# A change to a kernel

A Trainium2 kernel in Tile. Each change is traced through the code before it is run; then its result is given, and at the end why.

## The inputs

From the reference program:

~~~python
D_MODEL = 2048
BATCH = 1
SEQ = 512
DEPTH = 2
D_MIX = D_MODEL
CONV_W = D_MIX // 4
CONV_K = 3
SB_HEADS = 8
SB_HD = 128
SB_W = SB_HEADS * SB_HD
SB_BLOCK = 128
GLA_HEADS = 4
GLA_W = D_MIX - CONV_W - SB_W
GLA_DV = GLA_W // GLA_HEADS
GLA_DK = GLA_DV // 2
GLA_LR = 16
GLA_TAU = 16.0
GLA_CHUNK = 64
EPS = 1e-6
IN_SPLITS = (CONV_W,) * 4 + (SB_W,) * 4 + (GLA_HEADS * GLA_DK,) * 2 + (GLA_W,) * 2 + (GLA_LR,)
N_IN = sum(IN_SPLITS)
kernel_name = "hybrid_conv_stickbreak_gla_parallel"
_drawn_inputs = setup_inputs
def setup_inputs(seed: int = 0) -> dict:
    key = jax.random.key(seed)
    ks = jax.random.split(key, 12)
    f32 = jnp.float32
    n = lambda k, shape: jax.random.normal(k, shape, f32)
    x = n(ks[0], (BATCH, SEQ, D_MODEL))
    norm_g = 1.0 + 0.02 * n(ks[1], (DEPTH, D_MODEL))
    w_in = n(ks[2], (DEPTH, D_MODEL, N_IN)) * D_MODEL ** -0.5
    conv_w = n(ks[3], (DEPTH, CONV_K, CONV_W)) * CONV_K ** -0.5
    conv_b = 0.02 * n(ks[4], (DEPTH, CONV_W))
    sb_qn_g = 1.0 + 0.02 * n(ks[5], (DEPTH, SB_HD))
    sb_kn_g = 1.0 + 0.02 * n(ks[6], (DEPTH, SB_HD))
    gla_w_up = n(ks[7], (DEPTH, GLA_LR, GLA_HEADS * GLA_DK)) * GLA_LR ** -0.5
    gla_b_up = 0.02 * n(ks[8], (DEPTH, GLA_HEADS * GLA_DK))
    gla_on_g = 1.0 + 0.02 * n(ks[9], (DEPTH, GLA_DV))
    w_out = n(ks[10], (DEPTH, D_MIX, D_MODEL)) * (D_MIX ** -0.5) * 0.5
    return {"x": x, "norm_g": norm_g, "w_in": w_in, "conv_w": conv_w, "conv_b": conv_b,
            "sb_qn_g": sb_qn_g, "sb_kn_g": sb_kn_g, "gla_w_up": gla_w_up, "gla_b_up": gla_b_up,
            "gla_on_g": gla_on_g, "w_out": w_out}
def setup_inputs(seed=0):
    import zlib
    import numpy as np
    out = dict(_drawn_inputs(seed))
    spreads = {}
    factors = {'norm_g': 4.135,
     'conv_b': 26.472,
     'sb_qn_g': 35.278,
     'sb_kn_g': 35.661,
     'gla_b_up': 63.602,
     'gla_on_g': 64.0}
    for name, (base, spread) in spreads.items():
        noise = np.random.default_rng([zlib.crc32(name.encode()), seed]).standard_normal(out[name].shape)
        drawn = base * np.exp(spread * noise) if base else spread * noise
        out[name] = __import__('jax').numpy.asarray(drawn.astype(out[name].dtype))
    for name, factor in factors.items():
        out[name] = (out[name] * factor).astype(out[name].dtype)
    return out
~~~

## The kernel

This version passes the check below. Parts that the changes do not touch are left out, as marked.

~~~python
import concourse.bass as bass
import concourse.tile as tile
from concourse import bass_isa, mybir
from concourse._compat import with_exitstack
F32 = mybir.dt.float32
F16 = mybir.dt.float16
BF16 = mybir.dt.bfloat16
I32 = mybir.dt.int32
U8 = mybir.dt.uint8
AF = mybir.ActivationFunctionType
ALU = mybir.AluOpType
AX = mybir.AxisListType
LNEXP = "natural_log_exp_and_others"
PSUM = bass.MemoryType.PSUM
DRAM = bass.MemoryType.DRAM
P = 128
EPS = 1e-6
TAU = 16.0
XBITS = 7.0
RED = bass_isa.ReduceOp
MAGIC = 12582912.0
CV_H, CV_B, CV_C, CV_G = 0, 512, 1024, 1536
SB_Q, SB_K, SB_V, SB_G = 2048, 3072, 4096, 5120
GL_Q, GL_K, GL_V, GL_G, GL_LR = 6144, 6400, 6656, 7168, 7680
CHUNKS = ((((3, 0), (2, 512)), (3, 2)), (((0, 0), (1, 128)), (0, 1)))
SEVEN = {"gla": (), "conv0": (1,), "sb": (1,2,3), "conv1": (0,), "out": (2, 3, 4, 5, 6)}
@with_exitstack
def hybrid_trunk(ctx, tc, x, norm_g, w_in, conv_w, conv_b, sb_qn_g, sb_kn_g,
                 gla_w_up, gla_b_up, gla_on_g, w_out, out):
    nc = tc.nc
    V, S, G, T = nc.vector, nc.scalar, nc.gpsimd, nc.tensor
    depth, D = norm_g.shape
    seq = x.shape[1]
    KT = D // P
    NT = seq // P
    HK = KT // 2
    GW = 256
    LR = 16
    GX = GW + LR
    QK4 = HK // 2
    WT = QK4 * GX
    NG = D // GW
    const = ctx.enter_context(tc.tile_pool(name="const", bufs=1))
    stage = ctx.enter_context(tc.tile_pool(name="stage", bufs=4))
    wpool = ctx.enter_context(tc.tile_pool(name="wpool", bufs=6))
    big = ctx.enter_context(tc.tile_pool(name="big", bufs=2))
    work = ctx.enter_context(tc.tile_pool(name="work", bufs=2))
    small = ctx.enter_context(tc.tile_pool(name="small", bufs=2))
    psp = ctx.enter_context(tc.tile_pool(name="psp", bufs=3, space=PSUM))
    psz = ctx.enter_context(tc.tile_pool(name="psz", bufs=2, space=PSUM))
    psm = ctx.enter_context(tc.tile_pool(name="psm", bufs=1, space=PSUM))
    dram = ctx.enter_context(tc.tile_pool(name="dram", bufs=1, space=DRAM))
    uid = [0]
    def nm(s):
        uid[0] += 1
        return f"{s}_{uid[0]}"
    def sm(n, tag, bufs=None):
        return small.tile([P, n], F32, tag=tag, name=nm(tag), bufs=bufs)
    def wk(shape, tag, bufs=None, dt=F32):
        return work.tile(shape, dt, tag=tag, name=nm(tag), bufs=bufs)
    def newbig(tag, shape, dt):
        return big.tile(shape, dt, tag="big", name=nm(tag))
    def bank(pool, tag):
        return pool.tile([P, 512], F32, tag=tag, name=nm("ps" + tag))
    def bank2():
        return psz.tile([P, 2, 512], F32, tag="z", name=nm("psz"))
    S.preload_act_table_set(LNEXP)
    xin = x.rearrange("b s d -> (b s) d")
    xs = dram.tile([seq, D], F32, tag="xs", name="xs")
    mixd = dram.tile([KT, P, seq], F32, tag="mixd", name="mixd")
    xt = [newbig("x", [P, 2, D], F32) for _ in range(2)]
    def xload(t):
        nc.sync.dma_start(xt[t // 2][:, t % 2, :], xin[t * P:(t + 1) * P, :])
    grow = wk([4, D // 4], "e")
    nc.sync.dma_start(grow, norm_g[0].rearrange("(r c) -> r c", r=4))
    ngr = const.tile([P, depth, KT], F32, tag="ngr", name="ngr")
# ... lines 77 to 80 left out
    ones = const.tile([P, 1], F32, tag="ones", name="ones")
    V.memset(ones, 1.0)
    epst = const.tile([P, 1], F32, tag="epst", name="epst")
# ... lines 84 to 92 left out
    ident = const.tile([P, P], F32, tag="ident", name="ident")
    V.tensor_scalar(ident, colno, pno, None, ALU.is_equal)
    LEV = [64, 32, 16, 8, 4, 2, 1, 0]
    masks = const.tile([P, len(LEV), P], U8, tag="masks", name="masks")
    def make_masks():
        bits = wk([P, 2, P], "e", dt=I32)
        V.tensor_copy(bits[:, 0, :], colno)
        V.tensor_copy(bits[:, 1, :], pno.to_broadcast([P, P]))
        V.tensor_tensor(bits[:, 0, :], bits[:, 0, :], bits[:, 1, :], ALU.bitwise_xor)
        far = bits[:, 1, :].bitcast(F32)
        V.tensor_copy(far, bits[:, 0, :])
        V.tensor_scalar(bits[:, 1, :], bits[:, 1, :], 0x7F800000, None, ALU.bitwise_and)
        for li, h in enumerate(LEV):
            V.tensor_scalar(masks[:, li, :], far, float(h), None, ALU.is_equal)
    avg = const.tile([P, 1], F32, tag="avg", name="avg")
    G.memset(avg, 1.0 / P)
    HT = P // 2
    def gains(l):
        gb = [wk([P, D // 2], "g") for _ in range(2)]
        for h in range(2):
            S.dma_start(gb[h], norm_g[l, h * (D // 2):(h + 1) * (D // 2)].partition_broadcast(P))
        return gb
    NP = depth * (12 + 4 + 1 + 1 + 2 + 1)
# ... lines 116 to 130 left out
    par = const.tile([P, NP], F32, tag="par", name="par")
    def pcol(k, i):
        return par[:, base[k] + i:base[k] + i + 1]
    def allmax(src, n, tag):
        gm = sm(n, tag + "gm")
        G.partition_all_reduce(gm, src, P, RED.absmax)
        return gm
    def pow2(dst, m, lift, tag):
        c = sm(dst.shape[-1], tag + "pc")
        V.tensor_scalar(c, m, 2.0 ** -90, None, ALU.max)
        V.tensor_scalar(c.bitcast(I32), c.bitcast(I32), 0x7F800000, None, ALU.bitwise_and)
        V.tensor_scalar(dst, c, 2.0 ** lift, None, ALU.mult)
    def rsqrt(dst, src, scale, n, tag):
        r0 = sm(n, tag + "r0")
        S.activation(r0, src, AF.Ln, scale=scale, bias=epst)
        S.activation(r0, r0, AF.Exp, scale=-0.5)
        m = sm(n, tag + "rm")
        V.tensor_scalar(m, src, scale, EPS, ALU.mult, ALU.add)
        t = sm(n, tag + "rt")
        V.scalar_tensor_tensor(t, r0, -0.5, r0, ALU.mult, ALU.mult)
        V.tensor_tensor(t, t, m, ALU.mult)
        V.scalar_tensor_tensor(dst, t, 1.5, r0, ALU.add, ALU.mult)
    identb = const.tile([P, P], BF16, tag="identb", name="identb")
# ... lines 154 to 156 left out
    def gain_bits(i):
        S.activation(g3[:, i, :], grow, AF.Copy)
        if i < 2:
            V.tensor_tensor(grow, grow, g3[:, i, :], ALU.subtract)
    gps_ = [bank2(), bank2()]
    def spread(h):
        for a in range(2):
            r = 2 * h + a
            for i in range(3):
                T.matmul(gps_[h][:, a, :], identb[:4, r:r + 1].to_broadcast([4, P]), g3[:, i, :], start=i == 0,
                         stop=i == 2)
    def gain_copy(h):
        gb.append(wk([P, D // 2], "g"))
        S.activation(gb[h], gps_[h].rearrange("p a c -> p (a c)"), AF.Copy)
    xun = const.tile([P, depth], F32, tag="xun", name="xun")
    kg = const.tile([P, depth, P], F32, tag="kg", name="kg")
    zun = const.tile([P, depth], F32, tag="zun", name="zun")
    nzun = const.tile([P, depth], F32, tag="nzun", name="nzun")
    nbu = const.tile([P, depth, 2], F32, tag="nbu", name="nbu")
    onmax = const.tile([P, depth], F32, tag="onmax", name="onmax")
    gmx = sm(depth, "gmx")
    gain_bits(0)
    V.tensor_reduce(gmx, ngr, AX.X, ALU.max, apply_absolute_value=True)
# ... lines 180 to 190 left out
    xsc = const.tile([P, depth], F32, tag="xsc", name="xsc")
    xub = const.tile([P, depth], F32, tag="xub", name="xub")
    V.tensor_scalar(xub, xun.bitcast(I32), 1.0, (50 - 127 - MAGIC) * 2.0 ** 23, ALU.mult, ALU.add)
    V.tensor_scalar(xsc.bitcast(I32), xun.bitcast(I32), -1.0, float(254 << 23), ALU.mult, ALU.add)
    negi = wk([P, P], "ga", dt=F16)
    V.tensor_scalar(negi, ident, -1.0, None, ALU.mult)
    cmask = const.tile([P, P], BF16, tag="cmask", name="cmask")
    V.tensor_scalar(cmask, colno, pno, -1e30, ALU.is_ge, ALU.mult)
    def layer_consts():
# ... lines 200 to 202 left out
        for l in range(depth):
            V.tensor_reduce(onmax[:, l:l + 1], pcol("on", l), AX.X, ALU.max, apply_absolute_value=True)
            V.tensor_scalar(onmax[:, l:l + 1], onmax[:, l:l + 1], float(P) ** 0.5, None, ALU.mult)
            gq = sm(2, "kg")
            V.scalar_tensor_tensor(gq[:, 0:1], pcol("qn", l), float(P) ** -0.5, pcol("kn", l), ALU.mult, ALU.mult)
            V.tensor_scalar(gq[:, 1:2], allmax(gq[:, 0:1], 1, "k"), 2.0 ** -20, None, ALU.max)
            pow2(zun[:, l:l + 1], gq[:, 1:2], -20.0, "k")
# ... lines 210 to 217 left out
    specs = []
    modes = []
    def plan(l, src, cols, seven):
        specs.append((l, src, cols))
        modes.append(seven)
    for l in range(depth):
        for n, cols in enumerate(([(GL_V, GW)], [(GL_V + GW, GW), (GL_LR, LR)], [(GL_Q, GW)], [(GL_K, GW)],
                                  [(GL_G, GW)], [(GL_G + GW, GW)])):
            plan(l, w_in, cols, n in SEVEN["gla"])
        for j in range(2):
            if j:
                for jj in range(4):
                    for n, c0 in enumerate((SB_V, SB_G, SB_Q, SB_K)):
                        plan(l, w_in, [(c0 + jj * GW, GW)], n in SEVEN["sb"])
            for n, c0 in enumerate((CV_H, CV_C, CV_G, CV_B)):
                plan(l, w_in, [(c0 + j * GW, GW)], n in SEVEN["conv1" if j else "conv0"])
        for gi in range(NG):
            plan(l, w_out, [(gi * GW, GW)], gi in SEVEN["out"])
    ratio = {}
    loaded = {}
    cursor = [0]
    def load(i):
        with tc.high_priority():
            load_(i)
    staged, peak, scales = {}, {}, {}
    def junk(n):
        return wk([P, HK * GW], "junk", 1, dt=U8)[:, :n]
    def fetch(i):
        l, src, cols = specs[i]
        staged[i] = st = []
        for h in range(2):
            s_ = stage.tile([P, HK, GW], F32, tag="st", name=nm("st"))
            c0 = cols[0][0]
            nc.sync.dma_start(
                s_, src[l, h * HK * P:(h + 1) * HK * P, c0:c0 + GW].rearrange("(k p) n -> p k n", p=P))
            st.append(s_)
        if len(cols) > 1:
            c0, w = cols[1]
            staged[i, 2] = s_ = wk([P, KT, LR], "ga")
            nc.sync.dma_start(s_, src[l, :, c0:c0 + w].rearrange("(k p) n -> p k n", p=P))
    def wmax(i, h):
        if h == 0:
            peak[i] = sm(2 + len(specs[i][2]) // 2, "wm")
        S.activation(junk(HK * GW).rearrange("p (k n) -> p k n", k=HK), staged[i][h], AF.Square,
                     accum_out=peak[i][:, h:h + 1])
        if h and len(specs[i][2]) > 1:
            S.activation(junk(KT * LR).rearrange("p (k n) -> p k n", k=KT), staged[i, 2], AF.Square,
                         accum_out=peak[i][:, 2:3])
    def wscale(i):
        l, src, cols = specs[i]
        m = sm(1, "wq")
        if i:
            pk = peak.pop(i)
            gm = sm(pk.shape[-1], "wgm")
            G.partition_all_reduce(gm, pk, P, RED.add)
            if pk.shape[-1] > 2:
                V.tensor_tensor(gm[:, 0:1], gm[:, 0:1], gm[:, 2:3], ALU.add)
            V.tensor_scalar(m, gm[:, 0:1], gm[:, 1:2], 2.0 ** -120, ALU.add, ALU.max)
        else:
            ps = bank(psm, "m")[:, :1]
            pk = peak.pop(i)
            for j, (a, b) in enumerate(((ones, pk[:, 0:1]), (ones, pk[:, 1:2]), (pk[:, 2:3], pk[:, 2:3]))):
                T.matmul(ps, a.to_broadcast([P, P]), b, start=j == 0, stop=j == 2)
            V.tensor_scalar(m, ps, 2.0 ** -120, None, ALU.max)
# ... lines 282 to 284 left out
        u = sm(1, "wu", bufs=6)
        V.tensor_scalar(u.bitcast(I32), m, 2.0 ** 23, ratio[l] if src is w_out else xub[:, l:l + 1],
                        ALU.mult, ALU.add)
        loaded[i] = ([], u)
        scales[i] = sc
    def wtile(i):
        w = wpool.tile([P, 2, WT], F16, tag="w", name=nm("w"))
        loaded[i][0].append(w)
        return w
    def wpeak0(part):
        if part == 0:
            peak[0] = sm(3, "wm0")
        if part < 2:
            ks = slice(0, HK) if part == 0 else slice(HK // 2, HK)
            n = (ks.stop - ks.start) * GW
            S.activation(junk(n).rearrange("p (k n) -> p k n", n=GW), staged[0][part][:, ks, :GW], AF.Square,
                         accum_out=peak[0][:, part:part + 1])
        else:
            V.tensor_reduce(peak[0][:, 2:3], staged[0][1][:, :HK // 2, :GW], AX.XY, ALU.max,
                            apply_absolute_value=True)
    def quarter(i, q, hl):
        n = sum(c[1] for c in specs[i][2])
        return loaded[i][0][q][:, hl, :QK4 * n].rearrange("p (k n) -> p k n", n=n)
    def staged4(i, q):
        return staged[i][q // 2][:, (q % 2) * QK4:(q % 2 + 1) * QK4, :]
    def whi0(h, q, eng):
        wtile(0)
        hi = quarter(0, 2 * h + q, 0)
        if eng is S:
            S.activation(hi, staged4(0, 2 * h + q), AF.Copy, scale=scales[0])
        else:
            V.tensor_scalar(hi, staged4(0, 2 * h + q), scales[0], None, ALU.mult)
    his = {}
    los = {}
    def whi(i, q):
        wtile(i)
        if len(specs[i][2]) > 1:
            S.activation(quarter(i, q, 0)[:, :, GW:], staged[i, 2][:, q * QK4:(q + 1) * QK4, :], AF.Copy,
                         scale=scales[i])
        his.setdefault(i, []).append(S.activation(quarter(i, q, 0)[:, :, :GW], staged4(i, q), AF.Copy, scale=scales[i]))
    def wlo(i, q):
        hi, lo = (quarter(i, q, h) for h in range(2))
        los[i] = V.scalar_tensor_tensor(lo[:, :, :GW], staged4(i, q), scales[i], hi[:, :, :GW], ALU.mult, ALU.subtract)
        if len(specs[i][2]) > 1:
            V.scalar_tensor_tensor(lo[:, :, GW:], staged[i, 2][:, q * QK4:(q + 1) * QK4, :], scales[i], hi[:, :, GW:],
                                   ALU.mult, ALU.subtract)
# ... lines 331 to 333 left out
        def part(x):
            w = wtile(i)
            hi, lo = (w[:, h, :HK * P].rearrange("p (k n) -> p k n", n=P) for h in range(2))
            his.setdefault(i, []).append(S.activation(hi, x, AF.Copy, scale=scales[i]))
            V.scalar_tensor_tensor(lo, x, scales[i], hi, ALU.mult, ALU.subtract)
# ... lines 339 to 349 left out
    def load_(i):
        with tc.issue_after(his[i - 1][min(1, len(his[i - 1]) - 1)].ins):
            for h in range(2):
                wmax(i, h)
        wscale(i)
        if modes[i]:
            right(i)
            return
        for q in range(4):
            whi(i, q)
            wlo(i, q)
    def weights():
        i = cursor[0]
        cursor[0] += 1
        if i + 2 < len(specs):
            with tc.high_priority():
                fetch(i + 2)
        if i and i + 1 < len(specs):
            load(i + 1)
        return loaded.pop(i)
# ... lines 370 to 377 left out
    def xnorm(l, t):
        tot = ssq[:, t, 0:1]
        if l:
            tot = sm(1, "xtot")
            V.tensor_reduce(tot, ssq[:, t, :], AX.X, ALU.add)
        rstd = sm(1, "xrstd")
        rsqrt(rstd, tot, 1.0 / D, 1, "x")
        rs_ = sm(1, "xrs")
        V.tensor_tensor(rs_, rstd, xsc[:, l:l + 1], ALU.mult)
        xscale[t] = rs_
    def xgain(t, h):
        xv = xt[t // 2][:, t % 2, h * (D // 2):(h + 1) * (D // 2)]
        V.scalar_tensor_tensor(xv, xv, xscale[t], gb[h], ALU.mult, ALU.mult)
    xps = {}
    def xhigh(t, h, dst):
        xv = xt[t // 2][:, t % 2, :]
        xps[t, h] = ps = bank2().rearrange("p a (k c) -> p (a k) c", c=P)
        for i in range(HK):
            k = h * HK + i
            T.matmul(ps[:, i, :], xv[:, k * P:(k + 1) * P], ident, start=i % 4 == 0, stop=True, is_transpose=True,
                     skip_group_check=True)
        S.activation(dst[0][:, h * HK:(h + 1) * HK, t, :], ps, AF.Copy)
    def xlow(t, h, dst, on_pe):
        ps = xps.pop((t, h))
        xh, xl = (a[:, h * HK:(h + 1) * HK, t, :] for a in dst)
        if not on_pe:
            V.tensor_tensor(xl, ps, xh, ALU.subtract)
            return
        for i in range(0, HK, 4):
            T.matmul(ps[:, i:i + 4, :], negi, xh[:, i:i + 4, :], start=False, stop=True, skip_group_check=True)
        S.activation(xl, ps, AF.Copy)
# ... lines 409 to 422 left out
    mix = [const.tile([P, KT, NT, P], F16, tag=f"act{i}", name=f"act{i}") for i in range(2)]
    def xsquare(t):
        S.activation(junk(D), xt[t // 2][:, t % 2, :], AF.Square, accum_out=ssq[:, t, 0:1])
# ... lines 426 to 483 left out
    def wview(w, hl, k, n):
        return w[k // QK4][:, hl, (k % QK4) * n:(k % QK4 + 1) * n]
    def project_cols():
        w, u = weights()
        ps = [bank(psp, "p") for _ in range(2)]
# ... lines 489 to 502 left out
        ps = [bank(psp, "p") for _ in range(2)]
# ... lines 504 to 514 left out
    def project_by_token(n):
        w, u = weights()
        for t in range(NT):
            o = bank(psp, "p")
            for i, (a_, part) in enumerate(((xh, 0), (xl, 0), (xh, 1))):
                for k in range(KT):
                    T.matmul(o[:, :n], a_[:, k, t, :], wview(w, part, k, n),
                             start=i == 0 and k == 0, stop=i == 2 and k == KT - 1)
            yield t, o, u
    def quarters(sums):
        def own(th, kh):
            return [a[:, kh * HK:(kh + 1) * HK, 2 * th:2 * th + 2, :] for a in mix]
        return own(0, 0), sums[1], own(0, 1), sums[0], sums[2], sums[3], own(1, 1)
# ... lines 528 to 543 left out
        def tmp(tag):
            return wk([P, 2 * P], tag, 1)
# ... lines 546 to 572 left out
        def __init__(self, dst):
            self.dst = dst
        def add(self, o, ps, s):
            V.tensor_tensor(o, ps, s, ALU.add)
        def sub(self, o, ps, s):
            V.tensor_tensor(o, ps, s, ALU.subtract)
        def first(self, ps):
            with tc.high_priority():
                S.activation(self.dst(0, 0), self.like(ps), AF.Copy)
        def last4(self, vv, ps):
            with tc.high_priority():
                V.tensor_tensor(self.dst(1, 1), self.like(vv), self.like(ps), ALU.subtract)
        def plus(self, r, c, ps, s):
            with tc.high_priority():
                V.tensor_tensor(self.dst(r, c), self.like(ps), self.like(s), ALU.add)
        def like(self, a):
            return a
    def cols7(sums, dst):
        def at(r, c):
            return dst[:, c, r * 2 * P:(r + 1) * 2 * P]
        return seven(quarters(sums), True, lambda u: Raw(at))
    class RawToks(Raw):
        def like(self, a):
            return a.rearrange("p (t c) -> p t c", c=P)
    def toks7(sums, dst):
        def at(r, c):
            return dst[:, 2 * r:2 * r + 2, c * P:(c + 1) * P]
        return seven(quarters(sums), False, lambda u: RawToks(at))
    def column_sums(pieces):
        tt = V.tensor_tensor
        for x11, x12, x21, x22 in pieces:
            tt(x22, x21, x22, ALU.subtract)
            tt(x21, x11, x21, ALU.subtract)
            tt(x11, x22, x11, ALU.subtract)
            tt(x12, x12, x11, ALU.add)
# ... lines 608 to 629 left out
    for l in range(depth):
        last = l == depth - 1
        m32 = None
        def cols(dst):
            if modes[cursor[0]]:
                u = cols7(sums, dst)
                return [dst[:, c, :] for c in range(2)], u
            return project_cols()
        def toks(tag, bufs):
            if modes[cursor[0]]:
                raw = wk([P, NT, GW], tag, bufs)
                u = toks7(sums, raw)
                return [raw[:, 2 * b:2 * b + 2, :].rearrange("p t c -> p (t c)") for b in range(2)], u, raw
            return *project_toks(), None
        def gate(mx=None):
            g = wk([P, 2, seq], "g")
            ps, u = cols(g)
            for c in range(2):
                if ps[c].tensor is not g.tensor:
                    with tc.high_priority():
                        S.activation(g[:, c, :], ps[c], AF.Copy)
            ps = [g[:, c, :] for c in range(2)]
            nu = sm(1, "nu")
            S.activation(nu, u, AF.Copy, scale=-1.0)
            for c in range(2):
                a = wk([P, seq], "ga")
                S.activation(a, ps[c], AF.Exp, scale=nu)
                V.tensor_scalar(a, a, 2.0 ** 62, None, ALU.min)
                S.activation(a, a, AF.Ln, bias=1.0)
                S.activation(a, a, AF.Exp, scale=-1.0)
                V.scalar_tensor_tensor(g[:, c, :], ps[c], u, a, ALU.mult, ALU.mult)
            if mx is not None:
                V.tensor_reduce(mx, g, AX.XY, ALU.max, apply_absolute_value=True)
            return g
        pmix = sm(8, "pmix")
        def mixscale(j, m, tag):
            pow2(pmix[:, j:j + 1], m, -12.0, tag)
        def spill(k, y):
            nc.sync.dma_start(mixd[k], y)
        gv = [wk([P, 2, NT, GW], "v", dt=F16) for _ in range(2)]
        gu = sm(2, "gu")
        def split_v(v, t, o):
            S.activation(v[:, 0, t, :], o, AF.Copy, scale=2.0 ** -14)
            V.scalar_tensor_tensor(v[:, 1, t, :], o, 2.0 ** -14, v[:, 0, t, :], ALU.mult, ALU.subtract)
# ... lines 674 to 744 left out
        gg = []
# ... lines 746 to 751 left out
        def split_src(e, dst, b):
            hi, lo = (dst(a) for a in src16[b])
            S.activation(hi, e, AF.Copy)
            V.tensor_tensor(lo, e, hi, ALU.subtract)
        def split_tgt(e, b):
            for hh in range(2):
                hs = slice(hh * HT, (hh + 1) * HT)
                eh = e[hs].rearrange("p (g c) -> p g c", c=HT)
                hi, lo = (a[hs, :, hh, :] for a in tgt16[b])
                S.activation(hi, eh, AF.Copy)
                V.tensor_tensor(lo, eh, hi, ALU.subtract)
        def mm3(o, sb, ss, tb, g0, g1):
            for i, (a, b) in enumerate(((0, 0), (0, 1), (1, 0))):
                T.matmul(o, src16[sb][a][:, ss], tgt16[tb][b][:, g0:g1].rearrange("p g h c -> p (g h c)"),
                         start=i == 0, stop=i == 2)
        tsl = [slice(t * P, (t + 1) * P) for t in range(NT)]
        for p in range(2):
# ... lines 769 to 774 left out
                def sides(a):
                    a4 = a.rearrange("p (b s j) -> p b s j", s=2, j=h)
                    return a4[:, :, 0, :], a4[:, :, 1, :]
# ... lines 778 to 811 left out
            for two, bias in ((0, (nT[:, p, 0:1], None, nT[:, p, 2:3], None)),
# ... lines 813 to 815 left out
                for t in range(NT):
                    tgt = int(t >= 2 if two else t % 2)
                    et = e[:, tgt, n[tgt] * P:(n[tgt] + 1) * P]
                    n[tgt] += 1
                    S.activation(et, Pp[:, tsl[t]], AF.Exp, scale=(-1.0 if tgt else 1.0) / TAU,
                                 bias=bias[t] if bias[t] is not None else 0.0)
                    V.scalar_tensor_tensor(et, et, 1.0, (q_ if tgt else k_)[:, tsl[t]], ALU.min, ALU.mult)
                split_src(e[:, 0, :], lambda a: a[:, :256], two)
                split_tgt(e[:, 1, :], two)
            for i in range(NT):
                S.activation(att16[0][:, i], attd[:, i], AF.Copy, scale=2.0 ** -21)
                V.scalar_tensor_tensor(att16[1][:, i], attd[:, i], 2.0 ** -21, att16[0][:, i], ALU.mult, ALU.subtract)
            ax = [wk([P, 2, 512], tag, dt=F16) for tag in ("za", "za", "e")]
            aps = bank2()
            mm3(aps[:, 0, :256], 0, tsl[0], 0, 0, 2)
# ... lines 831 to 834 left out
            for a, o in zip(ax, (aps[:, 0], aps[:, 1], aps2[:, 0])):
                S.activation(a[:, 0], o, AF.Copy, scale=2.0 ** -21)
                V.scalar_tensor_tensor(a[:, 1], o, 2.0 ** -21, a[:, 0], ALU.mult, ALU.subtract)
            ops2 = bank2()
            for hh in range(2):
                ops_ = ops2[:, hh, :]
                seqmm = [(tsl[t], t, [a[:, t, hh, :] for a in att16]) for t in range(NT)]
                for t, cs, a, g0, g1 in ((0, tsl[1], ax[0], 0, 2), (2, tsl[3], ax[0], 2, 4),
                                         (0, slice(256, 512), ax[1], 0, 4), (1, slice(256, 512), ax[2], 0, 4)):
                    seqmm.append((cs, t, [a[:, i].rearrange("p (g h c) -> p g h c", h=2, c=HT)[:, g0:g1, hh, :]
                                          for i in range(2)]))
                for i, (cs, t, a) in enumerate(seqmm):
                    for n, (vi, ai) in enumerate(((0, 0), (0, 1), (1, 0))):
                        T.matmul(ops_[:, cs], gv[p][:, vi, t, hh * P:(hh + 1) * P], a[ai], start=i == n == 0,
                                 stop=i == len(seqmm) - 1 and n == 2, skip_group_check=True)
            for hh in range(2):
                ops_ = ops2[:, hh, :]
                o_ = wk([P, seq], "za")
                V.tensor_scalar(o_, ops_, gu[:, p:p + 1], None, ALU.mult)
                sq = wk([P, seq], "e")
                S.activation(sq, o_, AF.Square)
                ms = bank(psm, "m")
                T.matmul(ms, avg.to_broadcast([P, P]), sq, start=True, stop=True)
                r_ = wk([P, seq], "e")
                S.activation(r_, ms, AF.Ln, bias=epst)
                S.activation(r_, r_, AF.Exp, scale=-0.5)
                V.tensor_tensor(sq, r_, r_, ALU.mult)
                V.scalar_tensor_tensor(sq, ms, EPS, sq, ALU.add, ALU.mult)
                V.tensor_scalar(sq, sq, -0.5, 1.5, ALU.mult, ALU.add)
                V.tensor_tensor(r_, r_, sq, ALU.mult)
                V.tensor_tensor(o_, o_, r_, ALU.mult)
                V.scalar_tensor_tensor(o_, o_, pcol("on", l), gg[p][:, hh, :], ALU.mult, ALU.mult)
                spill(12 + 2 * p + hh, o_)
        def mix_unit():
            pmx = allmax(pmix, 8, "r")
            V.tensor_reduce(pmx[:, 0:1], pmx, AX.X, ALU.max)
            ratio[l] = sm(1, "rub")
            V.tensor_scalar(ratio[l], pmx[:, 0:1].bitcast(I32), 1.0, (50 - 127 - MAGIC) * 2.0 ** 23, ALU.mult, ALU.add)
            rp = sm(1, "rpm")
            V.reciprocal(rp, pmx[:, 0:1])
            return rp
        def mix_load():
            m = [newbig("m", [P, HK, seq], F32) for _ in range(2)]
            for k0 in (0, 4, 8, 12):
                for k in range(k0, k0 + 4):
                    if k not in (2, 3, 10, 11):
                        nc.sync.dma_start(m[k // HK][:, k % HK, :], mixd[k])
            return m
        def mix_split(k, s_):
            y = m32[k // HK][:, k % HK:k % HK + 2, :]
            hi, lo = (a[:, k:k + 2].rearrange("p k t c -> p k (t c)") for a in mix)
            S.activation(hi, y, AF.Copy, scale=s_)
            V.scalar_tensor_tensor(lo, y, s_, hi, ALU.mult, ALU.subtract)
        def mix_sums(s_):
            h = seq // 2
            views = [[m32[kh][:, :, th * h:(th + 1) * h] for kh in range(2)] for th in range(2)]
            for k in (0, HK // 2):
                column_sums([[views[th][kh][:, k:k + HK // 2, :] for th, kh in ((0, 0), (0, 1), (1, 0), (1, 1))]])
            tags = iter((("g", 2), ("g", 2), ("zw", 1), ("raw", 2), ("raw", 2), ("v", 2), ("v", 2), ("qp", 1)))
            sums = {}
            for i, (th, kh) in ((1, (0, 0)), (0, (1, 1)), (2, (1, 0)), (3, (0, 1))):
                sums[i] = hi, lo = [wk([P, HK, 2, P], *next(tags), F16) for _ in range(2)]
                for k in (0, HK // 2):
                    ks = slice(k, k + HK // 2)
                    y = views[th][kh][:, ks, :]
                    a, b = (x[:, ks].rearrange("p k t c -> p k (t c)") for x in (hi, lo))
                    S.activation(a, y, AF.Copy, scale=s_)
                    V.scalar_tensor_tensor(b, y, s_, a, ALU.mult, ALU.subtract)
            return sums
        def conv_in(j, then=lambda: None):
            hb = wk([P, 2, seq], "qT")
            made = modes[cursor[0]]
            ph, uh = cols(hb)
            if not made:
                for c in range(2):
                    S.activation(hb[:, c, :], ph[c], AF.Copy)
            then()
            y = wk([P, 2, seq], "kT")
            ps, u = cols(y)
            uu = sm(1, "uu")
            V.tensor_tensor(uu, uh, u, ALU.mult)
            for c in range(2):
                V.scalar_tensor_tensor(hb[:, c, :], ps[c], uu, hb[:, c, :], ALU.mult, ALU.mult)
            for c in range(2):
                ch = 2 * j + c
                def w_(i):
                    return pcol("cw", (l * 3 + i) * 4 + ch)
                V.tensor_scalar(y[:, c, :], hb[:, c, :], w_(2), pcol("cb", l * 4 + ch), ALU.mult, ALU.add)
                for d in (1, 2):
                    V.scalar_tensor_tensor(y[:, c, d:], hb[:, c, :seq - d], w_(2 - d), y[:, c, d:], ALU.mult, ALU.add)
            then()
            return y
        def conv_out(j, y, then=lambda: None):
            g = gate()
            V.tensor_tensor(y, y, g, ALU.mult)
            bound = sm(2, "cm")
            def limit(m):
                V.tensor_reduce(m, y, AX.XY, ALU.max, apply_absolute_value=True)
                return m
            then()
            s_ = None
            if j:
                V.tensor_scalar(bound[:, 1:2], limit(bound[:, 0:1]), loaded[cursor[0]][1], 2.0 ** 28, ALU.mult, ALU.mult)
                mixscale(j, bound[:, 1:2], "c")
                s_ = mix_unit()
            ps, u = cols(None if j else wk([P, 2, seq], "qT"))
            for c in range(2):
                V.scalar_tensor_tensor(m32[0][:, 2 + c, :] if j else y[:, c, :], ps[c], u, y[:, c, :], ALU.mult, ALU.mult)
            if not j:
                mixscale(j, limit(bound[:, 0:1]), "c")
                for c in range(2):
                    spill(2 * j + c, y[:, c, :])
            return s_
        conv_out(0, conv_in(0))
        later = []
        held = []
        def go():
            if later:
                later.pop(0)()
        def attend(j, qT, kT, vh, vl, vu, g):
            th = [None, None]
            def scores(hh):
                th[hh] = wk([P, 2, 10, P], "th", 2, F16)
                for n, (qtiles, _) in enumerate(CHUNKS):
                    zw = sum((t + 1) * P for t, _ in qtiles)
                    z = bank2().rearrange("p a c -> p (a c)")
                    for t, o in qtiles:
                        for i, (a_, b_) in enumerate(((0, 0), (0, 1), (1, 0))):
                            T.matmul(z[:, o:o + (t + 1) * P], qT[:, a_, t, hh, :], kT[:, b_, :t + 1, hh, :],
                                     start=i == 0 and o % 512 == 0, stop=False, skip_group_check=True)
                        T.matmul(z[:, o + t * P:o + (t + 1) * P], identb, cmask, start=False, stop=True,
                                 skip_group_check=True)
                    a = wk([P, 896], "za")
                    parts = a.bitcast(F16)
                    a = a[:, :zw]
                    zs = zun[:, l:l + 1]
                    S.activation(a, z[:, :zw], AF.Abs, scale=zs)
                    S.activation(a, a, AF.Exp, scale=-1.0)
                    S.activation(a, a, AF.Ln, bias=1.0)
                    w = wk([P, zw], "zw", 1)
                    S.activation(w, z[:, :zw], AF.Relu, scale=zs)
                    for t, o in qtiles:
                        grow_, keep_ = (x[:, o:o + (t + 1) * P][:, ::-1] for x in (w, a))
                        V.tensor_tensor_scan(keep_, grow_, keep_, 0.0, ALU.add, ALU.add)
                    V.scalar_tensor_tensor(w, z[:, :zw], zs, a, ALU.mult, ALU.subtract)
                    S.activation(w, w, AF.Exp)
                    wh, wl = parts[:, :zw], parts[:, 896:896 + zw]
                    S.activation(wh, w, AF.Copy, scale=2.0 ** 14)
                    V.scalar_tensor_tensor(wl, w, 2.0 ** 14, wh, ALU.mult, ALU.subtract)
                    for i, part in enumerate((wh, wl)):
                        nc.sync.dma_start_transpose(th[hh][:, i, 7 * n:7 * n + zw // P, :], part)
            def values(hh):
                hs = slice(hh * P, (hh + 1) * P)
                op = bank(psm, "m").rearrange("p (t c) -> p t c", c=P)
                k = 4 + 2 * j + hh
                y = wk([P, NT, P], "e") if m32 is None else \
                    m32[k // HK][:, k % HK, :].rearrange("p (t c) -> p t c", c=P)
                for n, (qtiles, cols) in enumerate(CHUNKS):
                    at = {t: 7 * n + o // P for t, o in qtiles}
                    top, q0 = max(at), min(at)
                    for kt in range(top + 1):
                        ts_ = [t for t in cols if t >= kt]
                        first = at[ts_[0]] + kt
                        step = at[cols[1]] - at[cols[0]]
                        c0 = 2 * n + cols.index(ts_[0])
                        for i, (a_, b_) in enumerate(((vh, 0), (vh, 1), (vl, 0))):
                            T.matmul(op[:, c0:c0 + len(ts_), :], a_[:, kt, hs],
                                     th[hh][:, b_, first:first + (len(ts_) - 1) * step + 1:step, :],
                                     start=n == i == kt == 0, stop=n == 1 and i == 2 and kt == top,
                                     skip_group_check=True)
                for n, (_, cols) in enumerate(CHUNKS):
                    q0 = min(cols)
                    a = op[:, 2 * n:2 * n + 2, :]
                    V.scalar_tensor_tensor(y[:, q0:q0 + 2, :], a[:, ::-1, :] if cols[0] > cols[1] else a, vu,
                                           g[:, hh, q0 * P:(q0 + 2) * P].rearrange("p (t c) -> p t c", c=P),
                                           ALU.mult, ALU.mult)
                if m32 is None:
                    spill(k, y.rearrange("p t c -> p (t c)"))
            prior = held.pop() if held else lambda: None
            if j < 3:
                held.append(lambda: values(1))
                later.extend((lambda: scores(0), prior, lambda: scores(1), lambda: values(0)))
            else:
                later.extend((lambda: scores(0), lambda: (prior(), scores(1)), lambda: values(0), lambda: values(1)))
        for j in range(4):
            bm = sm(2, "bm")
            ps, u, _ = toks("raw", 2)
            vhl = wk([P, 2, NT, GW], "v", dt=F16)
            vh, vl = vhl[:, 0], vhl[:, 1]
            for b in range(2):
                bs = slice(2 * b, 2 * b + 2)
                v3 = ps[b].rearrange("p (a c) -> p a c", a=2)
                S.activation(vh[:, bs, :], v3, AF.Copy, scale=2.0 ** -14)
                V.scalar_tensor_tensor(vl[:, bs, :], v3, 2.0 ** -14, vh[:, bs, :], ALU.mult, ALU.subtract)
            vu = sm(1, "vu")
            S.activation(vu, u, AF.Copy)
            go()
            g = gate(bm[:, 1:2])
            m = sm(1, "sbm")
            V.tensor_scalar(m, bm[:, 1:2], vu, 2.0 ** 28, ALU.mult, ALU.mult)
            mixscale(2 + j, m, "b")
            go()
            qkT = []
            for gain in (None, kg[:, l, :]):
                ps, u, raw = toks("raw", 2)
                sq = sm(8, "qs")
                made = raw is not None
                raw = raw if made else wk([P, NT, GW], "raw")
                for b in range(2):
                    rb = raw[:, 2 * b:2 * b + 2, :]
                    if not made:
                        S.activation(rb, ps[b].rearrange("p (a c) -> p a c", a=2), AF.Copy)
                    e = wk([P, 2 * GW], "e")
                    S.activation(e, rb.rearrange("p a c -> p (a c)"), AF.Square)
                    V.tensor_reduce(sq[:, 4 * b:4 * b + 4], e.rearrange("p (a c) -> p a c", c=P), AX.X, ALU.add)
                u2 = sm(1, "qu2")
                V.tensor_scalar(u2, u, u, 1.0 / P, ALU.mult, ALU.mult)
                rs = sm(8, "qr")
                rsqrt(rs, sq, u2, 8, "q")
                V.tensor_scalar(rs, rs, u, None, ALU.mult)
                if gain is None:
                    r8 = raw.rearrange("p a (h c) -> p (a h) c", c=P)
                    V.tensor_tensor(r8, r8, rs.rearrange("p (a o) -> p a o", o=1).to_broadcast([P, 8, P]), ALU.mult)
                else:
                    for t in range(NT):
                        for hh in range(2):
                            rp = raw[:, t, hh * P:(hh + 1) * P]
                            V.scalar_tensor_tensor(rp, rp, rs[:, 2 * t + hh:2 * t + hh + 1], gain, ALU.mult, ALU.mult)
                top = 2.0 ** 10 if gain is None else 1.0
                parts = wk([P, 2, NT * GW], "qp", 1, F16)
                S.activation(parts[:, 0], raw.rearrange("p t c -> p (t c)"), AF.Copy, scale=top)
                V.scalar_tensor_tensor(parts[:, 1], raw.rearrange("p t c -> p (t c)"), top, parts[:, 0],
                                       ALU.mult, ALU.subtract)
                nT_ = wk([P, 2, NT, 2, P], "kT" if qkT else "qT", dt=F16)
                for i in range(2):
                    nc.sync.dma_start_transpose(nT_[:, i].rearrange("p t h c -> p (t h) c"), parts[:, i])
                qkT.append(nT_)
                go()
            attend(j, *qkT, vh, vl, vu, g)
        y = conv_in(1, go)
        m32 = mix_load()
        s_ = conv_out(1, y, go)
        while later:
            go()
        LATE = (10, 11, 2, 3)
        for k in (0, 4, 6, 8, 12, 14, 10, 2):
            mix_split(k, s_)
        if any(modes[cursor[0]:cursor[0] + NG]):
            sums = mix_sums(s_)
        if not last:
            xt = [newbig("x", [P, 2, D], F32) for _ in range(2)]
            ssq = sm(NT * NG, "ssq").rearrange("p (t g) -> p t g", g=NG)
            gb = gains(l + 1)
        res_src = xin if l == 0 else xs
        def land(gi, dst, t, n, c0, w, ot):
            to = out[0] if last else xs
            nc.sync.dma_start(to[t * P:(t + n) * P, c0:c0 + w].rearrange("(t p) c -> p t c", p=P), dst)
            if not last:
                if ot is not None:
                    nc.sync.dma_start(xt[t // 2][:, t % 2:t % 2 + n, c0:c0 + w], dst)
        def square(gi, t, dst):
            S.activation(junk(GW), dst, AF.Square, accum_out=ssq[:, t, gi:gi + 1])
        def place(gi, t, n, c0, w, ot):
            if ot is not None:
                o = c0 - gi * GW
                return ot[:, t:t + n, o:o + w]
            return xt[t // 2][:, t % 2:t % 2 + n, c0:c0 + w]
        def finish(gi, t, n, ps, u, rt, ot):
            dst = place(gi, t, n, gi * GW, GW, ot)
            V.scalar_tensor_tensor(dst, ps.rearrange("p (a c) -> p a c", c=GW)[:, :n, :], u, rt[:, t:t + n, :],
                                   ALU.mult, ALU.add)
            land(gi, dst, t, n, gi * GW, GW, ot)
            if not last:
                for i in range(n):
                    square(gi, t + i, dst[:, i, :])
        class Residual:
            def __init__(self, gi, u, rt, ot):
                self.gi, self.unit, self.rt, self.ot = gi, u, rt, ot
            def at(self, r, c):
                return (place(self.gi, 2 * r, 2, self.gi * GW + c * P, P, self.ot),
                        self.rt[:, 2 * r:2 * r + 2, c * P:(c + 1) * P])
            def like(self, a):
                return a.rearrange("p (t c) -> p t c", c=P)
            def add(self, o, ps, s):
                V.scalar_tensor_tensor(o, ps, self.unit, s, ALU.mult, ALU.add)
            def sub(self, o, ps, s):
                V.scalar_tensor_tensor(o, ps, self.unit, s, ALU.mult, ALU.subtract)
            def first(self, ps):
                dst, r = self.at(0, 0)
                with tc.high_priority():
                    V.scalar_tensor_tensor(dst, self.like(ps), self.unit, r, ALU.mult, ALU.add)
            def last4(self, vv, ps):
                self.nu = sm(1, "nu")
                S.activation(self.nu, self.unit, AF.Copy, scale=-1.0)
                dst, r = self.at(1, 1)
                V.tensor_tensor(r, self.like(vv), r, ALU.add)
                with tc.high_priority():
                    V.scalar_tensor_tensor(dst, self.like(ps), self.nu, r, ALU.mult, ALU.add)
            def plus(self, r_, c, ps, s):
                dst, r = self.at(r_, c)
                V.tensor_tensor(r, self.like(s), r, ALU.add)
                with tc.high_priority():
                    V.scalar_tensor_tensor(dst, self.like(ps), self.unit, r, ALU.mult, ALU.add)
        for gi in range(NG):
            rt = wk([P, NT, GW], "qT")
            S.dma_start(rt, res_src[:, gi * GW:(gi + 1) * GW].rearrange("(t p) c -> p t c", p=P))
            ot = wk([P, NT, GW], "kT") if last or gi < 2 else None
            if modes[cursor[0]]:
                seven(quarters(sums), False, lambda u: Residual(gi, u, rt, ot))
# ... lines 1144 to 1159 left out
_INS = ["x", "norm_g", "w_in", "conv_w", "conv_b", "sb_qn_g", "sb_kn_g",
        "gla_w_up", "gla_b_up", "gla_on_g", "w_out"]
_OUTS = [((1, 512, 2048), "float32")]
def kernel(**inputs):
# ... lines 1164 to 1170 left out
    for name in _INS:
        a = _np.ascontiguousarray(inputs[name])
        arrays[f"in_{name}_dram"] = a
        args.append(nc.dram_tensor(f"in_{name}_dram", a.shape, _mybir.dt.from_np(a.dtype), kind="ExternalInput").ap())
    for i, (shape, dtype) in enumerate(_OUTS):
        dt = _mybir.dt.from_np(_np.dtype(dtype))
        args.append(nc.dram_tensor(f"out_{i}_dram", shape, dt, kind="ExternalOutput").ap())
# ... lines 1178 to 1183 left out
~~~

## The check

Each version is built for the chip and then run in the instruction-level simulator with its race detector on. The run must end, and the outputs must be finite and agree with the reference within bounds. A version can fail by a data race, a semaphore race, a deadlock, NaN or inf, wrong values, a read of memory that it has not written, or a refusal by the build. The simulator fills memory that was never written with NaN and refuses most reads of bytes that still belong to an earlier tile. Tile gives a tile its slot at its first write; tiles of one tag take their slots in the order in which the code first writes them, while other ready work may be reordered; a deadlock over slots is found when the kernel is built.

## Change 1, to the kernel above

~~~diff
--- before.py
+++ after.py
@@ -227,7 +227,7 @@
         for j in range(2):
             if j:
                 for jj in range(4):
-                    for n, c0 in enumerate((SB_V, SB_G, SB_Q, SB_K)):
+                    for n, c0 in ((2, SB_Q), (3, SB_K), (0, SB_V), (1, SB_G)):
                         plan(l, w_in, [(c0 + jj * GW, GW)], n in SEVEN["sb"])
             for n, c0 in enumerate((CV_H, CV_C, CV_G, CV_B)):
                 plan(l, w_in, [(c0 + j * GW, GW)], n in SEVEN["conv1" if j else "conv0"])
@@ -858,12 +858,11 @@
                 r_ = wk([P, seq], "e")
                 S.activation(r_, ms, AF.Ln, bias=epst)
                 S.activation(r_, r_, AF.Exp, scale=-0.5)
-                V.tensor_tensor(sq, r_, r_, ALU.mult)
-                V.scalar_tensor_tensor(sq, ms, EPS, sq, ALU.add, ALU.mult)
-                V.tensor_scalar(sq, sq, -0.5, 1.5, ALU.mult, ALU.add)
-                V.tensor_tensor(r_, r_, sq, ALU.mult)
-                V.tensor_tensor(o_, o_, r_, ALU.mult)
-                V.scalar_tensor_tensor(o_, o_, pcol("on", l), gg[p][:, hh, :], ALU.mult, ALU.mult)
+                V.scalar_tensor_tensor(sq, ms, EPS, r_, ALU.add, ALU.mult)
+                V.tensor_tensor(sq, sq, r_, ALU.mult)
+                V.scalar_tensor_tensor(r_, sq, 3.0, r_, ALU.subtract, ALU.mult)
+                V.scalar_tensor_tensor(r_, r_, -0.5, o_, ALU.mult, ALU.mult)
+                V.scalar_tensor_tensor(o_, r_, pcol("on", l), gg[p][:, hh, :], ALU.mult, ALU.mult)
                 spill(12 + 2 * p + hh, o_)
         def mix_unit():
             pmx = allmax(pmix, 8, "r")
@@ -947,7 +946,6 @@
             return s_
         conv_out(0, conv_in(0))
         later = []
-        held = []
         def go():
             if later:
                 later.pop(0)()
@@ -1010,30 +1008,9 @@
                                            ALU.mult, ALU.mult)
                 if m32 is None:
                     spill(k, y.rearrange("p t c -> p (t c)"))
-            prior = held.pop() if held else lambda: None
-            if j < 3:
-                held.append(lambda: values(1))
-                later.extend((lambda: scores(0), prior, lambda: scores(1), lambda: values(0)))
-            else:
-                later.extend((lambda: scores(0), lambda: (prior(), scores(1)), lambda: values(0), lambda: values(1)))
+            later.extend((lambda: scores(0), lambda: scores(1), lambda: values(0), lambda: values(1)))
         for j in range(4):
             bm = sm(2, "bm")
-            ps, u, _ = toks("raw", 2)
-            vhl = wk([P, 2, NT, GW], "v", dt=F16)
-            vh, vl = vhl[:, 0], vhl[:, 1]
-            for b in range(2):
-                bs = slice(2 * b, 2 * b + 2)
-                v3 = ps[b].rearrange("p (a c) -> p a c", a=2)
-                S.activation(vh[:, bs, :], v3, AF.Copy, scale=2.0 ** -14)
-                V.scalar_tensor_tensor(vl[:, bs, :], v3, 2.0 ** -14, vh[:, bs, :], ALU.mult, ALU.subtract)
-            vu = sm(1, "vu")
-            S.activation(vu, u, AF.Copy)
-            go()
-            g = gate(bm[:, 1:2])
-            m = sm(1, "sbm")
-            V.tensor_scalar(m, bm[:, 1:2], vu, 2.0 ** 28, ALU.mult, ALU.mult)
-            mixscale(2 + j, m, "b")
-            go()
             qkT = []
             for gain in (None, kg[:, l, :]):
                 ps, u, raw = toks("raw", 2)
@@ -1070,7 +1047,23 @@
                     nc.sync.dma_start_transpose(nT_[:, i].rearrange("p t h c -> p (t h) c"), parts[:, i])
                 qkT.append(nT_)
                 go()
+            ps, u, _ = toks("raw", 2)
+            vhl = wk([P, 2, NT, GW], "v", dt=F16)
+            vh, vl = vhl[:, 0], vhl[:, 1]
+            for b in range(2):
+                bs = slice(2 * b, 2 * b + 2)
+                v3 = ps[b].rearrange("p (a c) -> p a c", a=2)
+                S.activation(vh[:, bs, :], v3, AF.Copy, scale=2.0 ** -14)
+                V.scalar_tensor_tensor(vl[:, bs, :], v3, 2.0 ** -14, vh[:, bs, :], ALU.mult, ALU.subtract)
+            vu = sm(1, "vu")
+            S.activation(vu, u, AF.Copy)
+            go()
+            g = gate(bm[:, 1:2])
+            m = sm(1, "sbm")
+            V.tensor_scalar(m, bm[:, 1:2], vu, 2.0 ** 28, ALU.mult, ALU.mult)
+            mixscale(2 + j, m, "b")
             attend(j, *qkT, vh, vl, vu, g)
+            go()
         y = conv_in(1, go)
         m32 = mix_load()
         s_ = conv_out(1, y, go)
~~~

### Trace

1. Hunks in diff order.
   - `plan` loop: the four `sb` specs per `jj` go from V, G, Q, K to Q, K, V, G, with explicit `n`.
   - GLA output norm: six V instructions become five, on `sq`, `r_`, `o_` and PSUM `ms`.
   - `held = []` is removed.
   - The end of `attend`: always extends `later` with scores(0), scores(1), values(0), values(1).
   - The `j` loop: the V projection and gate move behind Q/K. A `go()` between gate and Q goes away, and one appears after `attend`. Tags involved include `raw`, `v`, `g`, `qT`, `kT`, `th`, `qp`.

2. Do specs and consumers still match? `modes[cursor[0]]` is read per projection, and `weights()` takes `specs` in order.
   - New plan per `jj`: Q (n=2, seven), K (n=3, seven), V (n=0, plain), G (n=1, seven), since `SEVEN["sb"]` is `(1,2,3)`.
   - New consumers per `j`: `toks` for None, `toks` for `kg`, `toks` for V, then `gate` calling `cols`. This is Q, K, V, G.
   - Each weight keeps the mode it had. Conv1 specs follow G as they followed K, both seven. The bodies of `right` and `seven` are left out; the neighbour kinds plain to seven, seven to plain and seven to seven all occur in the old order too. The columns match their use.

3. GLA algebra. Old: `r*(1.5-0.5*(ms+EPS)*r*r)*o_`, then gain and gate.
   - New: `sq=(ms+EPS)*r`; `sq*=r`; `r=(sq-3)*r`; `r=(r*-0.5)*o_`, which is `o*r*(1.5-0.5*sq)`. Then `o_=r*gain*gg`. The values are equal to rounding.
   - Operands: the first instruction has one PSUM input (`ms`) and one SBUF input (`r_`). The Trainium skill's PSUM page allows VectorE at most one tensor input from PSUM, and the rest are SBUF. In-place outputs cover their input exactly. `r_` is written by the Exp first, and Tile orders these through the accesses. Closed.

4. Slots under the new order, with two buffers each for `v`, `g`, `qT`, `kT`, `th`.
   - `qT`: Q(1) is written before scores(1) of j=0 is issued, so Q(0) and Q(1) are both live: two slots. Q(2) takes Q(0)'s slot, and its last reader, scores(1) of j=0, stands earlier in the code.
   - `kT`: K(1) comes after scores(1) of 0. Fine.
   - `v`: vhl(1) is written before values(1) of 0, giving two live. vhl(2) reuses vhl(0), whose last reader ran in the `go()` after V(1).
   - `g`: gate(1) comes after values(1) of 0. In `conv_out(1)` the gate coexists with g(3): two.
   - `th`: both tiles of j are consumed by values(0) and values(1) before scores(0) of j+1. This is easier than before.
   - None of the waits on a slot traced here points at a reader later in the code. No cycle is visible here.

5. Run `later` by hand with the new `go()` positions (after Q, after K, after V, after `attend`).
   - j=0: three calls find an empty list; `attend` adds 4; the final `go()` runs scores(0). 3 left.
   - j=1: after Q scores(1), after K values(0), after V values(1), all of j=0. 0 left. `attend` adds 4, `go()` runs scores(0) of 1. 3 left.
   - j=2 goes the same way with j=1's work. `vh`, `vl`, `vu`, `g` are passed as arguments of `attend`, so values of j use their own tensors.
   - j=3: values(1) of 2 runs after V(3); `attend(3)`; `go()` runs scores(0) of 3. Left: scores(1), values(0), values(1).

6. What runs in `conv_in(1, go)`? It has `then()` after `hb` and again before `return y`: two calls. The first runs scores(1) of 3, the second runs values(0) of 3. Only after that stands `m32 = mix_load()`. Then `conv_out(1, y, go)` has one `then()`, which runs values(1) of 3. `while later` has nothing left.

7. Which destination does values(0) of j=3 take? `k = 4 + 2 * j + hh` = 10. `y = wk([P, NT, P], "e") if m32 is None else m32[k // HK][...]` is evaluated when the lambda runs. `m32 = None` was set at the head of the layer and `mix_load` has not run, so `y` is a work tile. `if m32 is None: spill(k, ...)` then sends it to `mixd[10]`.

8. Does anything bring `mixd[10]` into `m32`? `mix_load` issues `nc.sync.dma_start(m[k // HK][:, k % HK, :], mixd[k])` only under `if k not in (2, 3, 10, 11)`. So 10 is skipped.
   - The other writers of `m32`: `conv_out(1)` writes `m32[0][:, 2 + c, :]`, that is k=2 and 3. values(1) of j=3 runs with `m32` set and writes k=11.
   - HK is 8, so k=10 is `m32[1][:, 2, :]`. No printed line writes these 512 floats per partition.

9. How was it before? With `held`, the two calls in `conv_in` ran scores(0) and `(prior(), scores(1))`. The prior spilled k=9, which `mix_load` does load. values(0) ran in `conv_out`, after `mix_load`, and values(1) in `while later`. Both wrote `m32` directly. The exclusion of 10 and 11 rested on that timing.

10. Who reads the hole? `for k in (0, 4, 6, 8, 12, 14, 10, 2): mix_split(k, s_)`: at k=10, `y = m32[1][:, 2:4, :]` takes rows 10 and 11. `S.activation(hi, y, ...)` reads both. `mix_sums` also goes over all of `m32`, since `SEVEN["out"]` is not empty.
   - The tile is `newbig("m", ...)` of tag "big" with two slots, earlier held by the `x` tiles. In layer 0 those bytes are x's old data, so the simulator refuses the read. Other rows of the tile have been written, so the tile does own a slot and no build-time cycle arises from this.

11. Other places: `mixscale(2 + j, ...)` still precedes `mix_unit` in `conv_out(1)`. `kg`, `zun` and `cmask` are unchanged. The spill of k=10 is a DRAM write nobody reads. `held` has no other printed use.

12. Weighing: the plan order, algebra and slots hold on the printed lines. The hole at k=10 is independent of scheduling, since it follows from Python order at build. It is met in layer 0 by `mix_split(10)`, before any output could be compared. The forecast is a refused read of bytes that still belong to an earlier tile, rather than a quiet wrong value.

Verdict before the run: it reads memory that it has not written, or goes out of bounds (chance of passing: 3 in 100).

### Result

The version read memory that it had not written, or went out of bounds.

~~~text
RuntimeError: Attempt to read data for sbuf tensor m_935_9167 (id: 819) accessed memory that's potentially conflicting with
  - s_138_999 (line 62, id: 138)
~~~

## Trying a fix

Step 8 found it: row 10 of `m32` stays unwritten. `m_935` is a `"big"` tile over bytes of `s_138`, which line 62, in `newbig`, made. The row already lies in `mixd[10]`, so `mix_load` has only to load it, which keeps the new order.

~~~diff
--- before.py
+++ after.py
@@ -877,5 +877,5 @@
             for k0 in (0, 4, 8, 12):
                 for k in range(k0, k0 + 4):
-                    if k not in (2, 3, 10, 11):
+                    if k not in (2, 3, 11):
                         nc.sync.dma_start(m[k // HK][:, k % HK, :], mixd[k])
             return m
~~~

The spill of `mixd[10]` stands before `mix_load` in both layers, so Tile makes the load wait for it. Rows 2, 3 and 11 are still written directly before `mix_split`, and all other rows are loaded. The patch adds one DMA per layer and no tile. The remaining risk is a later fault that the refused read hid, perhaps in the left-out code; the slot order on the printed lines holds. Chance of passing: 90 in 100.

The patched version passed the check.

The run confirms the cause and that the refused read was the only fault the check met; the patched version was not run on a chip. The patch cures the fault: row 10 now arrives through `mixd[10]` and its load follows the spill. Nothing of the change is given up: row 10 is spilled as in change 1, where the passing kernel wrote it directly into `m32`. The printed lines show no other place to mend.

## Why change 1 failed

The deciding rule comes from the code: an index left out of the load must be written while `m32` exists, because `values` chooses its destination when the closure is called. In the passing kernel no `go()` stood between `attend` and `conv_in`, so `values(0)` of j=3 ran in `conv_out`, after `mix_load`.

A chip would be harmed too (not run): by the code, row 10 of the mix would be the earlier tile's bytes, giving wrong output.

The trace in hindsight. Steps 5 to 8 decided it. One detail in step 10 is false: "In layer 0 those bytes are x's old data". The message names `s_138_999`, at the line that counts out to `newbig`'s `return big.tile`, so the previous tenant was a "big" tile created in lines not printed. Step 8 is also too wide in "No printed line writes these 512 floats per partition": `column_sums`, called from `mix_sums`, writes all rows of `m32` in place, row 10 included, but those instructions stand after `mix_split(10, s_)`, so the hole remains. The first result came after the build, which finds a deadlock over slots, so it does test step 4 for that; it does not test the values of steps 2 and 3; the patched version keeps those changes and passed, which settles them for the check, though no run tested any of them alone. Step 2 rested partly on the left-out bodies of `right` and `seven`.

To carry over. When deferred closures are rescheduled and they choose their destination from a variable at call time, run the queue by hand and check that each one runs on the intended side of that variable's assignment. Compare the result with any list of indices the later load skips.
